# A change to a kernel

A Trainium2 kernel in Tile for eight cores. Each change is traced through the code before it is run; then its result is given, and at the end why.

## The inputs

From the reference program:

~~~python
D_MODEL = 1024
BATCH = 1
SEQ = 512
DEPTH = 1
CONV_DIM = 512
CONV_WIDTH = 3
N_HEADS = 16
N_KV_HEADS = 4
HEAD_DIM = 64
GROUP = N_HEADS // N_KV_HEADS
CMP_LEN = 32
CMP_STRIDE = 16
CMP_HIDDEN = 256
SEL_LEN = 64
SEL_TOP = 16
WINDOW = 512
Q_BLOCK = 64
N_NSA_BRANCHES = 3
D_FF = -(-8 * D_MODEL // (3 * 256)) * 256
EPS = 1e-6
Q_COLS = N_HEADS * HEAD_DIM
KV_COLS = N_KV_HEADS * HEAD_DIM
IN_SIZES = (CONV_DIM, CONV_DIM, CONV_DIM, Q_COLS,
            KV_COLS, KV_COLS, KV_COLS, KV_COLS, KV_COLS, KV_COLS,
            N_NSA_BRANCHES * N_HEADS, D_MODEL, D_MODEL)
IN_COLS = sum(IN_SIZES)
kernel_name = "hybrid_shortconv_nsa_gated_merge"
_drawn_inputs = setup_float32
def setup_float32(seed: int = 0) -> dict:
    key = jax.random.key(0)
    ks = jax.random.split(key, 20)
    L = DEPTH
    nrm = lambda k, shape, fan_in: jax.random.normal(k, shape, jnp.float32) * (fan_in ** -0.5)
    gain = lambda k, shape: 1.0 + 0.05 * jax.random.normal(k, shape, jnp.float32)
    return {
        "x": jax.random.normal(ks[0], (BATCH, SEQ, D_MODEL), jnp.float32),
        "w_in": nrm(ks[1], (L, D_MODEL, IN_COLS), D_MODEL),
        "conv_w": nrm(ks[2], (L, CONV_WIDTH, CONV_DIM), CONV_WIDTH),
        "w_conv_out": nrm(ks[3], (L, CONV_DIM, D_MODEL), CONV_DIM),
        "cmp_pos_k": 0.1 * jax.random.normal(ks[4], (L, CMP_LEN, HEAD_DIM), jnp.float32),
        "cmp_w1_k": nrm(ks[5], (L, CMP_LEN * HEAD_DIM, CMP_HIDDEN), CMP_LEN * HEAD_DIM),
        "cmp_w2_k": nrm(ks[6], (L, CMP_HIDDEN, HEAD_DIM), CMP_HIDDEN),
        "cmp_pos_v": 0.1 * jax.random.normal(ks[7], (L, CMP_LEN, HEAD_DIM), jnp.float32),
        "cmp_w1_v": nrm(ks[8], (L, CMP_LEN * HEAD_DIM, CMP_HIDDEN), CMP_LEN * HEAD_DIM),
        "cmp_w2_v": nrm(ks[9], (L, CMP_HIDDEN, HEAD_DIM), CMP_HIDDEN),
        "w_attn_out": nrm(ks[10], (L, Q_COLS, D_MODEL), Q_COLS),
        "w_o": nrm(ks[11], (L, D_MODEL, D_MODEL), D_MODEL),
        "g_mix": gain(ks[12], (L, D_MODEL)),
        "g_ffn": gain(ks[13], (L, D_MODEL)),
        "w_gate": nrm(ks[14], (L, D_MODEL, D_FF), D_MODEL),
        "w_up": nrm(ks[15], (L, D_MODEL, D_FF), D_MODEL),
        "w_down": nrm(ks[16], (L, D_FF, D_MODEL), D_FF),
        "g_final": gain(ks[17], (D_MODEL,)),
    }
def setup_float32(seed=0):
    import zlib
    import numpy as np
    out = dict(_drawn_inputs(seed))
    spreads = {}
    factors = {'cmp_pos_k': 32.685, 'cmp_pos_v': 3.527}
    for name, (base, spread) in spreads.items():
        noise = np.random.default_rng([zlib.crc32(name.encode()), seed]).standard_normal(out[name].shape)
        drawn = base * np.exp(spread * noise) if base else spread * noise
        out[name] = __import__('jax').numpy.asarray(drawn.astype(out[name].dtype))
    for name, factor in factors.items():
        out[name] = (out[name] * factor).astype(out[name].dtype)
    return out
def setup_inputs():
    return {k: jnp.asarray(v).astype(jnp.bfloat16) for k, v in setup_float32(0).items()}
~~~

## The kernel

This version passes the check below.

~~~python
from concourse import mybir
import concourse.bass as bass
from concourse.masks import make_identity, make_causal_mask
ACT = mybir.ActivationFunctionType
ALU = mybir.AluOpType
AX = mybir.AxisListType
BF = mybir.dt.bfloat16
F32 = mybir.dt.float32
I32 = mybir.dt.int32
ALL8 = ("core_a", "core_b", "hbm")
G8 = [list(range(8))]
EPS = 1e-6
NEG = -1.0e30
def input_shard_spec():
    return {
        "w_gate": (None, None, ALL8),
        "w_up": (None, None, ALL8),
        "w_down": (None, ALL8, None),
    }
def kernel(tc, ins, outs):
    nc = tc.nc
    out = outs[0]
    x = ins["x"]
    win = ins["w_in"]
    PE, DVE, SC, GP, SP = nc.tensor, nc.vector, nc.scalar, nc.gpsimd, nc.sync
    pid = nc.partition_id()
    kvh = pid // 2
    with tc.sbuf_pool(name="cst", bufs=1) as C, tc.sbuf_pool(name="wk", bufs=2) as W, \
            tc.sbuf_pool(name="tiny", bufs=4) as T, \
            tc.psum_pool(name="p2", bufs=2) as P, tc.psum_pool(name="p1", bufs=1) as P1:
        def bank(tag, shape=(128, 512), dt=F32):
            return (P if tag in ("pp", "s", "st") else P1).tile(list(shape), dt, name="b_" + tag, tag=tag)
        xtt = C.tile([128, 4, 1024], BF, name="xtt", tag="xt")
        xt = [xtt[:, t, :] for t in range(4)]
        for t in range(4):
            SP.dma_start(out=xt[t], in_=x[0, 128 * t:128 * (t + 1), :])
        gm = C.tile([8, 128], BF, name="gm")
        gf = C.tile([8, 128], BF, name="gf")
        SP.dma_start(out=gm[:], in_=ins["g_mix"][0, :].rearrange("(k p) -> k p", p=128))
        SP.dma_start(out=gf[:], in_=ins["g_ffn"][0, :].rearrange("(k p) -> k p", p=128))
        def wload(dst, start, n):
            SP.dma_start(out=dst, in_=win[0, :, bass.ds(start, n)].rearrange("(k p) f -> p k f", p=128))
        wq = C.tile([128, 8, 128], BF, name="wq")
        wkk = C.tile([128, 8, 128], BF, name="wkk")
        wvg = C.tile([128, 8, 134], BF, name="wvg")
        wg48 = C.tile([128, 8, 48], BF, name="wg48")
        wcv = C.tile([128, 8, 128], BF, name="wcv")
        wcb = C.tile([128, 8, 128], BF, name="wcb")
        wh = C.tile([128, 8, 64], BF, name="wh")
        wgc = C.tile([128, 8, 128], BF, name="wgc")
        wga = C.tile([128, 8, 128], BF, name="wga")
        wload(wkk[:, :, 0:64], 3072 + kvh * 64, 64)
        wload(wkk[:, :, 64:128], 3584 + kvh * 64, 64)
        wload(wq[:], 1536 + pid * 128, 128)
        wload(wvg[:, :, 0:64], 3328 + kvh * 64, 64)
        wload(wvg[:, :, 64:128], 3840 + kvh * 64, 64)
        wload(wg48[:], 4096, 48)
        wload(wcv[:, :, 0:64], 2560 + kvh * 64, 64)
        wload(wcv[:, :, 64:128], 2816 + kvh * 64, 64)
        wload(wcb[:, :, 0:64], 512 + pid * 64, 64)
        wload(wcb[:, :, 64:128], 0 + pid * 64, 64)
        wload(wh[:], 1024 + pid * 64, 64)
        cw = C.tile([64, 3], BF, name="cw")
        with nc.allow_non_contiguous_dma(reason="192 values"):
            SP.dma_start(out=cw[:], in_=ins["conv_w"][0, :, bass.ds(pid * 64, 64)].rearrange("k c -> c k"))
        wload(wgc[:], 4144 + pid * 128, 128)
        wload(wga[:], 5168 + pid * 128, 128)
        pos = C.tile([32, 128], BF, name="pos")
        SP.dma_start(out=pos[0:16, :], in_=ins["cmp_pos_k"][0].rearrange("(j p) d -> j (p d)", p=2))
        SP.dma_start(out=pos[16:32, :], in_=ins["cmp_pos_v"][0].rearrange("(j p) d -> j (p d)", p=2))
        w1 = [C.tile([128, 16, 256], BF, name=f"w1{n}", tag=f"w1{n}") for n in "kv"]
        w2 = [C.tile([128, 2, 64], BF, name=f"w2{n}") for n in "kv"]
        for i, n in enumerate("kv"):
            SP.dma_start(out=w1[i][:], in_=ins[f"cmp_w1_{n}"][0].rearrange("(j q) f -> q j f", q=128))
            SP.dma_start(out=w2[i][:], in_=ins[f"cmp_w2_{n}"][0].rearrange("(j q) f -> q j f", q=128))
        wco = C.tile([64, 8, 1024], BF, name="wco")
        SP.dma_start(out=wco[:], in_=ins["w_conv_out"][0].rearrange("(r p) f -> p r f", p=64))
        wao = C.tile([128, 8, 1024], BF, name="wao")
        wo = C.tile([128, 8, 1024], BF, name="wo")
        for hf in range(2):
            SP.dma_start(out=wao[:, 4 * hf:4 * hf + 4, :], in_=ins["w_attn_out"][0, 512 * hf:512 * hf + 512, :].rearrange("(r p) f -> p r f", p=128))
        for hf in range(2):
            SP.dma_start(out=wo[:, 4 * hf:4 * hf + 4, :], in_=ins["w_o"][0, 512 * hf:512 * hf + 512, :].rearrange("(r p) f -> p r f", p=128))
        xo = C.tile([128, 512], BF, name="xo")
        xr = x[0].rearrange("(t s a) f -> t s a f", s=8, a=16)
        for hf in range(2):
            for t in range(4):
                SP.dma_start(out=xo[64 * hf + 16 * t:64 * hf + 16 * t + 16, :],
                             in_=xr[t, bass.ds(pid, 1), :, 512 * hf:512 * hf + 512].rearrange("s a f -> (s a) f"))
        wg = C.tile([128, 8, 352], BF, name="wg")
        wu = C.tile([128, 8, 352], BF, name="wu")
        wd = C.tile([128, 3, 1024], BF, name="wd")
        SP.dma_start(out=wg[:], in_=ins["w_gate"][0].rearrange("(k p) f -> p k f", p=128))
        SP.dma_start(out=wu[:], in_=ins["w_up"][0].rearrange("(k p) f -> p k f", p=128))
        SP.dma_start(out=wd[:, 0:2, :], in_=ins["w_down"][0, 0:256, :].rearrange("(k p) f -> p k f", p=128))
        SP.dma_start(out=wd[0:96, 2, :], in_=ins["w_down"][0, 256:352, :])
        gfin = C.tile([128, 512], BF, name="gfin")
        for hf in range(2):
            SP.dma_start(out=gfin[64 * hf:64 * hf + 64, :], in_=ins["g_final"][512 * hf:512 * hf + 512].partition_broadcast(64))
        epst = C.tile([128, 1], F32, name="epst")
        DVE.memset(epst[:], EPS)
        warm = C.tile([128, 1], F32, name="warm")
        SC.activation(warm[:], epst[:], ACT.Sqrt)
        idn = C.tile([128, 128], BF, name="idn")
        make_identity(nc, idn[:])
        cm = C.tile([128, 128], BF, name="cm")
        make_causal_mask(nc, cm[:], mask_val=NEG)
        cmT = C.tile([128, 128], BF, name="cmT")
        GP.memset(cmT[:], 0.0)
        GP.affine_select(out=cmT[:], in_=cmT[:], compare_op=ALU.is_ge, fill=NEG, base=0, pattern=[[1, 128]], channel_multiplier=-1)
        kaug = [C.tile([66, 512], BF, name=f"kaug{b}") for b in range(2)]
        qaug = [C.tile([66, 512], BF, name=f"qaug{h}") for h in range(2)]
        for b in range(2):
            GP.memset(kaug[b][64:66, :], 0.0)
            GP.affine_select(out=kaug[b][64:66, :], in_=kaug[b][64:66, :], compare_op=ALU.not_equal, fill=1.0,
                             base=-b, pattern=[[0, 512]], channel_multiplier=1)
        vaug = C.tile([128, 2, 4, 65], BF, name="vaug")
        GP.memset(vaug[:], 1.0)
        mc = C.tile([128, 4, 32], F32, name="mc")
        GP.memset(mc[:], 0.0)
        GP.affine_select(out=mc[:], in_=mc[:], compare_op=ALU.is_ge, fill=NEG, base=-31, pattern=[[128, 4], [-16, 32]], channel_multiplier=1)
        vcb = C.tile([64, 128], BF, name="vcb")
        GP.memset(vcb[:], 0.0)
        upad = C.tile([64, 514], BF, name="upad")
        GP.memset(upad[:, 0:2], 0.0)
        pairf = C.tile([128, 2, 64], F32, name="pairf")
        GP.memset(pairf[:], 0.0)
        for hh in range(2):
            for h2 in range(2):
                GP.affine_select(out=pairf[:, hh, :], in_=pairf[:, hh, :], compare_op=ALU.not_equal, fill=1.0,
                                 base=-64 * h2, pattern=[[-1, 64]], channel_multiplier=1)
        onesf = C.tile([128, 128], F32, name="onesf")
        GP.memset(onesf[:], 1.0)
        msum = C.tile([128, 4, 64], BF, name="msum")
        GP.memset(msum[:], 0.0)
        for t in range(4):
            for r in range(8):
                GP.affine_select(out=msum[:, t, 16 * t:16 * t + 16], in_=msum[:, t, 16 * t:16 * t + 16], compare_op=ALU.not_equal, fill=1.0,
                                 base=-16 * r, pattern=[[-1, 16]], channel_multiplier=1)
        nT = C.tile([128, 8, 512], BF, name="nT", tag="big0")
        gmT = C.tile([128, 8], F32, name="gmT")
        gfT = C.tile([128, 8], F32, name="gfT")
        posT = C.tile([128, 32], BF, name="posT")
        oT = C.tile([128, 8, 64], BF, name="oT")
        bcv = C.tile([64, 8, 64], BF, name="bcv")
        Gs = C.tile([128, 8, 128], BF, name="Gs")
        oA = C.tile([128, 8, 64], BF, name="oA")
        bA = C.tile([64, 8, 64], BF, name="bA")
        GA = C.tile([128, 8, 128], BF, name="GA")
        perm = lambda ap: ap.rearrange("p (t s a) -> p t s a", t=4, s=8)
        pg = bank("m", (128, 64), BF)
        PE.transpose(pg[:, 0:8], gm[:], idn[0:8, 0:8])
        PE.transpose(pg[:, 8:16], gf[:], idn[0:8, 0:8])
        DVE.tensor_copy(gmT[:], pg[:, 0:8])
        DVE.tensor_copy(gfT[:], pg[:, 8:16])
        for t in range(4):
            ss = T.tile([128, 1], F32, name="ss")
            jk = W.tile([128, 1024], BF, name="jk")
            SC.activation(jk[:], xt[t], ACT.Square, accum_out=ss[:])
            r = T.tile([128, 1], F32, name="r")
            SC.activation(r[:], ss[:], ACT.Sqrt, scale=1.0 / 1024, bias=epst[:])
            DVE.reciprocal(r[:], r[:])
            xn = W.tile([128, 1024], BF, name="xn")
            DVE.tensor_scalar(xn[:], xt[t], r[:], None, op0=ALU.mult)
            pt = bank("pp" if t % 2 else "s", (128, 8, 128), BF)
            for k in range(8):
                PE.transpose(pt[:, k, :], xn[:, 128 * k:128 * k + 128], idn[:])
            DVE.tensor_tensor(nT[:, :, 128 * t:128 * t + 128], pt[:], gmT[:].unsqueeze(2).to_broadcast([128, 8, 128]), op=ALU.mult)
        blk = [C.tile([128, 16, 32], BF, name=f"blk{n}") for n in "kv"]
        gat = C.tile([128, 4, 6], F32, name="gat")
        def proj(w, m):
            ps = bank("pp")
            for k in range(8):
                PE.matmul(ps[0:m, :], lhsT=w[:, k, :], rhs=nT[:, k, :], start=(k == 0), stop=(k == 7))
            return ps
        ps = proj(wkk, 128)
        DVE.tensor_copy(kaug[0][0:64, :], ps[0:64, :])
        SC.copy(kaug[1][0:64, :], ps[64:128, :])
        ps = proj(wq, 128)
        SC.copy(qaug[0][0:64, :], ps[0:64, :])
        DVE.tensor_copy(qaug[1][0:64, :], ps[64:128, :])
        negm = [C.tile([128, 4, 2], BF, name=f"negm{h}") for h in range(2)]
        osum = C.tile([128, 4, 128], F32, name="osum")
        osb = C.tile([128, 4, 128], BF, name="osb")
        def row_max(h):
            mt = T.tile([128, 4, 2], F32, name="mt")
            for t in range(4):
                n = 128 * (t + 1)
                nb = 2 if t < 2 else 1
                for b0 in range(0, 2, nb):
                    s = bank("s", (128, nb, 512 // nb))
                    for bi in range(nb):
                        PE.matmul(s[:, bi, 0:n], lhsT=qaug[h][0:64, n - 128:n], rhs=kaug[b0 + bi][0:64, 0:n], start=True, stop=False)
                        PE.matmul(s[:, bi, n - 128:n], lhsT=idn[:], rhs=cm[:], start=False, stop=True)
                    DVE.tensor_reduce(mt[:, t, b0:b0 + nb], s[:, :, 0:n], axis=AX.X, op=ALU.max)
            DVE.tensor_scalar(negm[h][:], mt[:], -1.0, None, op0=ALU.mult)
            nm = bank("m", (66, 512), BF)
            for t in range(4):
                PE.transpose(nm[64:66, 128 * t:128 * t + 128], negm[h][:, t, :], idn[:])
            SC.copy(qaug[h][64:66, :], nm[64:66, :])
        def branch(h, b, first):
            pts = []
            for j in range(4):
                st = bank("st")
                n = 512 - 128 * j
                PE.matmul(st[:, 0:n], lhsT=kaug[b][:, 128 * j:128 * j + 128], rhs=qaug[h][:, 128 * j:512], start=True, stop=False)
                PE.matmul(st[:, 0:128], lhsT=idn[:], rhs=cmT[:], start=False, stop=True)
                pt = W.tile([128, 512], BF, name=f"pt{j}")
                SC.activation(pt[:, 0:n], st[:, 0:n], ACT.Exp, scale=0.125)
                pts.append(pt)
            o = bank("o", (128, 4, 65))
            for t in range(4):
                for j in range(t + 1):
                    PE.matmul(o[:, t, :], lhsT=pts[j][:, 128 * (t - j):128 * (t - j) + 128], rhs=vaug[:, b, j, :], start=(j == 0), stop=(j == t))
            ir = T.tile([128, 4], F32, name="ir")
            DVE.tensor_scalar(ir[:], o[:, :, 64], 1e-30, None, op0=ALU.max)
            DVE.reciprocal(ir[:], ir[:])
            DVE.tensor_tensor(ir[:], ir[:], gat[:, :, 2 * (b + 1) + h], op=ALU.mult)
            dst = osum[:, :, 64 * h:64 * h + 64]
            if first:
                DVE.tensor_tensor(dst, o[:, :, 0:64], ir[:].unsqueeze(2).to_broadcast([128, 4, 64]), op=ALU.mult)
            else:
                ob = W.tile([128, 4, 64], F32, name="ob")
                DVE.tensor_tensor(ob[:], o[:, :, 0:64], ir[:].unsqueeze(2).to_broadcast([128, 4, 64]), op=ALU.mult)
                DVE.tensor_tensor(dst, dst, ob[:], op=ALU.add)
        row_max(0)
        DVE.tensor_copy(wvg[:, :, 128:134].rearrange("p k (b h) -> p k b h", h=2),
                        wg48[:].rearrange("p k (b h) -> p k b h", h=16)[:, :, :, bass.ds(2 * pid, 2)])
        for t2 in range(2):
            pv = bank("m", (128, 2, 134))
            for t in range(2):
                for k in range(8):
                    tt = 2 * t2 + t
                    PE.matmul(pv[:, t, :], lhsT=nT[:, k, 128 * tt:128 * tt + 128], rhs=wvg[:, k, :], start=(k == 0), stop=(k == 7))
            for b in range(2):
                DVE.tensor_copy(vaug[:, b, 2 * t2:2 * t2 + 2, 0:64], pv[:, :, 64 * b:64 * b + 64])
            SC.activation(gat[:, 2 * t2:2 * t2 + 2, :], pv[:, :, 128:134], ACT.Tanh, scale=0.5)
        DVE.tensor_scalar(gat[:], gat[:], 0.5, 0.5, op0=ALU.mult, op1=ALU.add)
        branch(0, 0, True)
        row_max(1)
        branch(0, 1, False)
        branch(1, 0, True)
        branch(1, 1, False)
        pcb2 = proj(wcb, 128)
        ph = proj(wh, 64)
        hs = C.tile([64, 512], BF, name="hs")
        bs = C.tile([64, 512], BF, name="bs")
        SC.copy(hs[:], ph[0:64, :])
        SC.copy(bs[:], pcb2[64:128, :])
        cwf = C.tile([64, 3], F32, name="cwf")
        DVE.tensor_copy(cwf[:], cw[:])
        DVE.tensor_tensor(upad[:, 2:514], pcb2[0:64, :], hs[:], op=ALU.mult)
        cv = C.tile([64, 512], F32, name="cv")
        DVE.tensor_scalar(cv[:], upad[:, 0:512], cwf[:, 0:1], None, op0=ALU.mult)
        cv2 = C.tile([64, 512], F32, name="cv2")
        DVE.scalar_tensor_tensor(cv2[:], in0=upad[:, 1:513], scalar=cwf[:, 1:2], in1=cv[:], op0=ALU.mult, op1=ALU.add)
        cv3 = C.tile([64, 512], F32, name="cv3")
        DVE.scalar_tensor_tensor(cv3[:], in0=upad[:, 2:514], scalar=cwf[:, 2:3], in1=cv2[:], op0=ALU.mult, op1=ALU.add)
        DVE.tensor_tensor(bcv[:].rearrange("p s (t a) -> p t s a", t=4), perm(cv3[:]), perm(bs[:]), op=ALU.mult)
        for gi, w in enumerate((wgc, wga)):
            ps = proj(w, 128)
            tg = W.tile([128, 512], F32, name="tg")
            SC.activation(tg[:], ps[:], ACT.Tanh, scale=0.5)
            DVE.tensor_scalar(Gs[:, :, 64 * gi:64 * gi + 64].rearrange("p s (t a) -> p t s a", t=4), perm(tg[:]), 0.5, 0.5, op0=ALU.mult, op1=ALU.add)
        with tc.collective(replica_groups=G8, shared_outs=[GA[:], bA[:]], sems=2) as cc:
            s0, s1 = cc.sems
            i0 = cc.remote_dma_broadcast_einops(bA[:], bcv[:], remote_sem=s0, rearrange="R p S f -> S p R f")
            i1 = cc.remote_dma_broadcast_einops(GA[:], Gs[:], remote_sem=s1, rearrange="R p S f -> S p R f")
            cc.wait_inc(s0, i0, acquire=[bA[:]])
            cc.wait_inc(s1, i1, acquire=[GA[:]])
        ps = proj(wcv, 128)
        PE.transpose(pg[:, 32:64], pos[:], idn[0:32, 0:32])
        DVE.tensor_copy(posT[:], pg[:, 32:64])
        for i in range(2):
            src = ps[64 * i:64 * i + 64, :]
            for p in range(2):
                for jj in range(2):
                    ap = src[:, 16 * jj:16 * jj + 496].rearrange("d (n j p) -> d j n p", j=8, p=2)[:, :, :, p]
                    eng = SC.copy if (i + p) % 2 == 0 else DVE.tensor_copy
                    eng(blk[i][64 * p:64 * p + 64, 8 * jj:8 * jj + 8, 0:31], ap)
            DVE.tensor_copy(blk[i][:, :, 31:32], posT[:, 16 * i:16 * i + 16].unsqueeze(2))
        z = C.tile([128, 4, 32], F32, name="z")
        for i in range(2):
            pc = bank("m", (128, 2, 32))
            for hc in range(2):
                for j in range(16):
                    PE.matmul(pc[:, hc, :], lhsT=w1[i][:, j, 128 * hc:128 * hc + 128], rhs=blk[i][:, j, :], start=(j == 0), stop=(j == 15))
            pcb = T.tile([128, 2], F32, name="pcb")
            DVE.tensor_copy(pcb[:], pc[:, :, 31])
            DVE.tensor_tensor(z[:, 2 * i:2 * i + 2, :], pc[:], pcb[:].unsqueeze(2).to_broadcast([128, 2, 32]), op=ALU.add)
        z2 = C.tile([128, 4, 32], F32, name="z2")
        DVE.tensor_tensor(z2[:], z[:], z[:], op=ALU.mult)
        DVE.tensor_scalar(z2[:], z2[:], 0.044715, 1.0, op0=ALU.mult, op1=ALU.add)
        u = C.tile([128, 4, 32], F32, name="u")
        DVE.tensor_tensor(u[:], z2[:], z[:], op=ALU.mult)
        th = C.tile([128, 4, 32], F32, name="th")
        SC.activation(th[:], u[:], ACT.Tanh, scale=0.7978845608028654)
        ge = C.tile([128, 4, 32], BF, name="ge")
        DVE.scalar_tensor_tensor(ge[:], in0=th[:], scalar=1.0, in1=z[:], op0=ALU.add, op1=ALU.mult)
        pk = bank("m", (64, 128))
        for hc in range(2):
            PE.matmul(pk[:, 0:32], lhsT=w2[0][:, hc, :], rhs=ge[:, hc, :], start=(hc == 0), stop=(hc == 1))
        ge2 = C.tile([128, 2, 2, 32], BF, name="ge2")
        for d in range(2):
            DVE.tensor_copy(ge2[:, :, d, :], ge[:, 2:4, :])
        for hc in range(2):
            PE.matmul(pk[:, 64:128], lhsT=ge2[:, hc, :, :].rearrange("p a b -> p (a b)"), rhs=w2[1][:, hc, :], start=(hc == 0), stop=(hc == 1))
        kcm = C.tile([64, 32], BF, name="kcm")
        SC.activation(kcm[:], pk[:, 0:32], ACT.Copy, scale=0.5)
        SC.activation(vcb[0:32, 0:64], pk[0:32, 64:128], ACT.Copy, scale=0.5)
        SC.activation(vcb[32:64, 64:128], pk[32:64, 64:128], ACT.Copy, scale=0.5)
        sc = bank("m", (128, 4, 2, 32))
        for t in range(4):
            for h in range(2):
                PE.matmul(sc[:, t, h, :], lhsT=qaug[h][0:64, 128 * t:128 * t + 128], rhs=kcm[:], start=True, stop=True)
        sm = C.tile([128, 4, 2, 32], F32, name="sm")
        DVE.tensor_tensor(sm[:], sc[:], mc[:].unsqueeze(2).to_broadcast([128, 4, 2, 32]), op=ALU.add)
        mx = C.tile([128, 4, 2], F32, name="mxc")
        DVE.tensor_reduce(mx[:], sm[:], axis=AX.X, op=ALU.max)
        DVE.tensor_scalar(mx[:], mx[:], -1.0e20, None, op0=ALU.max)
        DVE.tensor_tensor(sm[:], sm[:], mx[:].unsqueeze(3).to_broadcast([128, 4, 2, 32]), op=ALU.subtract)
        pce = C.tile([128, 4, 2, 32], BF, name="pce")
        SC.activation(pce[:], sm[:], ACT.Exp, scale=0.125)
        dc = C.tile([128, 4, 2], F32, name="dc")
        DVE.tensor_reduce(dc[:], pce[:], axis=AX.X, op=ALU.add)
        DVE.tensor_scalar(dc[:], dc[:], 1e-30, None, op0=ALU.max)
        ic = C.tile([128, 4, 2], F32, name="ic")
        DVE.reciprocal(ic[:], dc[:])
        DVE.tensor_tensor(ic[:], ic[:], gat[:, :, 0:2], op=ALU.mult)
        pct = bank("m", (64, 512), BF)
        for t in range(4):
            PE.transpose(pct[:, 128 * t:128 * t + 128], pce[:, t].rearrange("p h n -> p (h n)"), idn[:])
        pcs = C.tile([64, 512], BF, name="pcs")
        SC.copy(pcs[:], pct[:])
        oc = bank("o", (128, 4, 2, 64))
        for t in range(4):
            PE.matmul(oc[:, t].rearrange("p h d -> p (h d)"), lhsT=pcs[:, 128 * t:128 * t + 128], rhs=vcb[:], start=True, stop=True)
        obc = C.tile([128, 4, 2, 64], F32, name="obc")
        DVE.tensor_tensor(obc[:], oc[:], ic[:].unsqueeze(3).to_broadcast([128, 4, 2, 64]), op=ALU.mult)
        DVE.tensor_tensor(osb[:], osum[:], obc[:].rearrange("p t h d -> p t (h d)"), op=ALU.add)
        pot = bank("m", (128, 512), BF)
        for t in range(4):
            PE.transpose(pot[:, 128 * t:128 * t + 128], osb[:, t, :], idn[:])
        DVE.tensor_copy(oT[:].rearrange("p s (t a) -> p t s a", t=4), perm(pot[:]))
        SC.activation(warm[:], oT[:, 0, 0:1], ACT.Square)
        SC.activation(warm[:], epst[:], ACT.Sqrt)
        with tc.collective(replica_groups=G8, shared_outs=[oA[:]], sems=1) as cc:
            (s0,) = cc.sems
            i0 = cc.remote_dma_broadcast_einops(oA[:], oT[:], remote_sem=s0, rearrange="R p S f -> S p R f")
            cc.wait_inc(s0, i0, acquire=[oA[:]])
        yc = bank("pp", (128, 8, 64))
        for c in range(8):
            for r in range(8):
                PE.matmul(yc[:, c, :], lhsT=wco[:, r, 128 * c:128 * c + 128], rhs=bA[:, r, :], start=(r == 0), stop=(r == 7))
        m1 = C.tile([128, 8, 64], F32, name="m1")
        DVE.tensor_tensor(m1[:], yc[:], GA[:, :, 0:64], op=ALU.mult)
        mix = C.tile([128, 8, 64], BF, name="mix")
        m2 = C.tile([128, 8, 64], F32, name="m2")
        for ch in range(2):
            ya = bank("s", (128, 4, 64))
            cs = slice(4 * ch, 4 * ch + 4)
            for c in range(4):
                for r in range(8):
                    cc_ = 4 * ch + c
                    PE.matmul(ya[:, c, :], lhsT=wao[:, r, 128 * cc_:128 * cc_ + 128], rhs=oA[:, r, :], start=(r == 0), stop=(r == 7))
            DVE.tensor_tensor(m2[:, cs, :], ya[:], GA[:, cs, 64:128], op=ALU.mult)
            DVE.tensor_tensor(mix[:, cs, :], m1[:, cs, :], m2[:, cs, :], op=ALU.add)
        ph = bank("st")
        for k in range(8):
            for hf in range(2):
                PE.matmul(ph[64 * hf:64 * hf + 64, :], lhsT=mix[:, k, :], rhs=wo[:, k, 512 * hf:512 * hf + 512], start=(k == 0), stop=(k == 7))
        hb = C.tile([128, 512], BF, name="hb")
        DVE.tensor_tensor(hb[:], ph[:], xo[:], op=ALU.add)
        jk2 = C.tile([128, 512], BF, name="jk2")
        ssh = C.tile([128, 1], F32, name="ssh")
        SC.activation(jk2[:], hb[:], ACT.Square, accum_out=ssh[:])
        pnt = bank("s", (128, 4, 2, 64), BF)
        for c in range(4):
            PE.transpose(pnt[:, c].rearrange("p h i -> p (h i)"), hb[:, 128 * c:128 * c + 128], idn[:])
        gh = C.tile([128, 2, 4, 64], BF, name="gh")
        for hf in range(2):
            DVE.tensor_tensor(gh[:, hf], pnt[:, :, hf, :], gfT[:, 4 * hf:4 * hf + 4].unsqueeze(2).to_broadcast([128, 4, 64]), op=ALU.mult)
        dsq = C.tile([128, 64], F32, name="dsq")
        DVE.tensor_scalar(dsq[:], pairf[:, 0, :], ssh[:], None, op0=ALU.mult)
        pss = bank("m", (128, 64))
        PE.matmul(pss[:], lhsT=onesf[:], rhs=dsq[:], start=True, stop=True)
        rr = C.tile([128, 64], F32, name="rr")
        SC.activation(rr[:], pss[:], ACT.Sqrt, scale=1.0 / 1024, bias=epst[:])
        DVE.reciprocal(rr[:], rr[:])
        n2 = [C.tile([128, 4, 64], BF, name=f"n2{i}") for i in range(2)]
        N2 = [C.tile([128, 4, 8, 64], BF, name=f"N2{i}", tag="w1" + "kv"[i]) for i in range(2)]
        for hf in range(2):
            DVE.tensor_tensor(n2[hf][:], gh[:, hf], rr[:].unsqueeze(1).to_broadcast([128, 4, 64]), op=ALU.mult)
        SC.activation(warm[:], rr[:, 0:1], ACT.Silu)
        h32 = C.tile([128, 512], F32, name="h32")
        DVE.tensor_tensor(h32[:], ph[:], xo[:], op=ALU.add)
        hlo = C.tile([128, 512], BF, name="hlo")
        DVE.tensor_tensor(hlo[:], h32[:], hb[:], op=ALU.subtract)
        with tc.collective(replica_groups=G8, shared_outs=[N2[0][:], N2[1][:]], sems=2) as cc:
            for hf in range(2):
                i0 = cc.remote_dma_broadcast_einops(N2[hf][:], n2[hf][:], remote_sem=cc.sems[hf], repeat="R p c f -> S p c R f")
            for hf in range(2):
                cc.wait_inc(cc.sems[hf], i0, acquire=[N2[hf][:]])
        act = C.tile([128, 3, 512], BF, name="act")
        Dtt = C.tile([128, 2, 4, 512], BF, name="Dtt", tag="xt")
        Dt = [Dtt[:, i] for i in range(2)]
        RS = [C.tile([128, 4, 512], BF, name=f"RS{i}") for i in range(2)]
        FA = C.tile([128, 8, 512], BF, name="FA", tag="big0")
        psf = bank("o")
        for hf in range(2):
            for i, src in enumerate((hb, hlo)):
                PE.matmul(psf[64 * hf:64 * hf + 64, :], lhsT=idn[:, 64 * hf:64 * hf + 64], rhs=src[:], start=(i == 0), stop=False)
        gps = [bank("pp"), bank("pp"), bank("s"), bank("s"), bank("st"), bank("st")]
        ms = (128, 128, 96)
        for kh in range(2):
            for j in range(3):
                for g, w in enumerate((wg, wu)):
                    for k in range(4):
                        PE.matmul(gps[2 * j + g][0:ms[j], :], lhsT=w[:, 4 * kh + k, 128 * j:128 * j + ms[j]],
                                  rhs=N2[kh][:, k].rearrange("p r i -> p (r i)"), start=(kh == 0 and k == 0), stop=(kh == 1 and k == 3))
        pr = lambda ap: ap.rearrange("p (s t a) -> p s t a", s=8, t=4)
        for j in range(3):
            m = ms[j]
            sg = W.tile([128, 512], F32, name="sg")
            SC.activation(sg[0:m, :], gps[2 * j][0:m, :], ACT.Silu)
            DVE.tensor_tensor(act[0:m, j, :].rearrange("p (t s a) -> p s t a", t=4, s=8), pr(sg[0:m, :]), pr(gps[2 * j + 1][0:m, :]), op=ALU.mult)
        tags = ["pp", "s", "st", "pp", "s", "st", "pp", "s"]
        for hf in range(2):
            for t in range(4):
                pd = bank(tags[4 * hf + t])
                for j in range(3):
                    PE.matmul(pd[:], lhsT=act[0:ms[j], j, 128 * t:128 * t + 128], rhs=wd[0:ms[j], j, 512 * hf:512 * hf + 512], start=(j == 0), stop=(j == 2))
                (SC.copy if t % 2 else DVE.tensor_copy)(Dt[hf][:, t, :], pd[:])
        SC.activation(warm[:], Dt[1][:, 3, 0:1], ACT.Square)
        SC.activation(warm[:], epst[:], ACT.Sqrt)
        with tc.collective(replica_groups=G8, shared_outs=[RS[0][:], RS[1][:]], sems=2) as cc:
            for hf in range(2):
                i0 = cc.remote_dma_broadcast_einops(RS[hf][:], Dt[hf], remote_sem=cc.sems[hf], rearrange="R (S a) t f -> S (R a) t f")
            for hf in range(2):
                cc.wait_inc(cc.sems[hf], i0, acquire=[RS[hf][:]])
        for hf in range(2):
            for t in range(4):
                PE.matmul(psf[64 * hf:64 * hf + 64, :], lhsT=msum[:, t, :], rhs=RS[hf][:, t, :], start=False, stop=(t == 3))
        FO = C.tile([128, 512], BF, name="FO")
        ssf = C.tile([128, 1], F32, name="ssf")
        SC.activation(jk2[:], psf[:], ACT.Square, accum_out=ssf[:])
        psr = bank("m", (128, 1))
        PE.matmul(psr[:], lhsT=pairf[:].rearrange("p a b -> p (a b)"), rhs=ssf[:], start=True, stop=True)
        rf = C.tile([128, 1], F32, name="rf")
        SC.activation(rf[:], psr[:], ACT.Sqrt, scale=1.0 / 1024, bias=epst[:])
        DVE.reciprocal(rf[:], rf[:])
        DVE.scalar_tensor_tensor(FO[:], in0=psf[:], scalar=rf[:], in1=gfin[:], op0=ALU.mult, op1=ALU.mult)
        with tc.collective(replica_groups=G8, shared_outs=[FA[:]], sems=1) as cc:
            (s0,) = cc.sems
            i0 = cc.remote_dma_broadcast_einops(FA[:], FO[:], remote_sem=s0, repeat="R p f -> S p R f")
            cc.wait_inc(s0, i0, acquire=[FA[:]])
        orr = out[0].rearrange("(t r a) f -> t a r f", t=4, r=8)
        for hf in range(2):
            for t in range(4):
                p0 = 64 * hf + 16 * t
                SP.dma_start(out=orr[t, :, :, 512 * hf:512 * hf + 512], in_=FA[p0:p0 + 16, :, :])
~~~

## The check

Each version is built for the chip and then run in the instruction-level simulator with its race detector on. The run must end, and the outputs must be finite and agree with the reference within bounds. A version can fail by a data race, a semaphore race, a deadlock, NaN or inf, wrong values, a read of memory that it has not written, or a refusal by the build. The simulator fills memory that was never written with NaN and refuses most reads of bytes that still belong to an earlier tile. Tile gives a tile its slot at its first write; tiles of one tag take their slots in the order in which the code first writes them, while other ready work may be reordered; a deadlock over slots is found when the kernel is built.

## Change 1, to the kernel above

~~~diff
--- before.py
+++ after.py
@@ -1,5 +1,6 @@
 from concourse import mybir
 import concourse.bass as bass
+from concourse.libnrt import get_dma_mask_from_physical, logical_to_physical_core_id, PhysicalAddress
 from concourse.masks import make_identity, make_causal_mask
 ACT = mybir.ActivationFunctionType
 ALU = mybir.AluOpType
@@ -401,11 +402,12 @@
                 i0 = cc.remote_dma_broadcast_einops(N2[hf][:], n2[hf][:], remote_sem=cc.sems[hf], repeat="R p c f -> S p c R f")
             for hf in range(2):
                 cc.wait_inc(cc.sems[hf], i0, acquire=[N2[hf][:]])
+        FA = C.tile([128, 8, 512], BF, name="FA", tag="big0")
+        GP.memset(FA[:], 0.0)
         act = C.tile([128, 3, 512], BF, name="act")
         Dtt = C.tile([128, 2, 4, 512], BF, name="Dtt", tag="xt")
         Dt = [Dtt[:, i] for i in range(2)]
         RS = [C.tile([128, 4, 512], BF, name=f"RS{i}") for i in range(2)]
-        FA = C.tile([128, 8, 512], BF, name="FA", tag="big0")
         psf = bank("o")
         for hf in range(2):
             for i, src in enumerate((hb, hlo)):
@@ -452,8 +454,15 @@
         DVE.scalar_tensor_tensor(FO[:], in0=psf[:], scalar=rf[:], in1=gfin[:], op0=ALU.mult, op1=ALU.mult)
         with tc.collective(replica_groups=G8, shared_outs=[FA[:]], sems=1) as cc:
             (s0,) = cc.sems
-            i0 = cc.remote_dma_broadcast_einops(FA[:], FO[:], remote_sem=s0, repeat="R p f -> S p R f")
-            cc.wait_inc(s0, i0, acquire=[FA[:]])
+            for arm in tc.SwitchCoreId([mybir.EngineType.Pool]):
+                me = arm.logical % 8
+                dst = logical_to_physical_core_id(arm.logical - me, arm.node_id_4 & 1, trn_type="TRN2")
+                mask = get_dma_mask_from_physical(arm.pa.phys, dst)
+                pa = PhysicalAddress.from_phys(dst)
+                cc.remote_dma(FA[:, me, :], FO[:], remote_sem=s0, pid=pa.pnc, routing_id=pa.rid, dma_engine_mask=mask)
+                tot = sum(bin(get_dma_mask_from_physical(logical_to_physical_core_id(arm.logical - me + r, arm.node_id_4 & 1, trn_type="TRN2"), dst)).count("1") for r in range(8))
+                if me == 0:
+                    cc.wait_inc(s0, tot, acquire=[FA[:]])
         orr = out[0].rearrange("(t r a) f -> t a r f", t=4, r=8)
         for hf in range(2):
             for t in range(4):
~~~

### Trace

1. The hunks in the diff's order.
 - Import hunk: adds `get_dma_mask_from_physical`, `logical_to_physical_core_id` and `PhysicalAddress`. No buffer is touched.
 - FA hunk: `FA = C.tile([128, 8, 512], BF, name="FA", tag="big0")` moves to just after the N2 collective, and `GP.memset(FA[:], 0.0)` is added. It touches the one slot of tag "big0", shared with `nT`, and the GpSimd queue.
 - Collective hunk: `remote_dma_broadcast_einops(FA[:], FO[:], ...)` and an unconditional `wait_inc` become a Pool-side switch over core ids. Each arm has one `remote_dma` to `FA[:, me, :]`, and the wait exists only where `me == 0`. It touches `FA`, `FO`, `s0`, the destination core and the engine mask.
 - The output loop is unchanged.

2. Slot and space. Does the earlier first write of `FA` collide with `nT`? `nT` is [128, 8, 512] bf16, which is 8 * 512 * 2 = 8192 bytes per partition. `FA` has the same size, so the slot does not grow. The pool has `bufs=1`. The last reader of `nT` is `ps = proj(wcv, 128)`, through `rhs=nT[:, k, :]`. It stands before the compression branch, and the memset stands after the N2 collective. No later line names `nT`. The release of `nT` therefore hangs on matmuls that do not need `FA`, and no cycle over the slot arises. `act`, `Dtt` and `RS` keep their own tags.

3. Legality of the memset. The target is SBUF, bf16, 128 partitions, on GpSimd. The Trainium skill's GPSIMD page lists memset among the engine's operations and bars only PSUM. The operand is legal. In the code, the neighbouring Pool instructions are those of the N2 collective before it and the RS collective after it, and no instruction of theirs reads `FA`.

4. The memset against arriving data. Could core 3's transfer land in core 0's `FA[:, 3, :]` and then be zeroed by a late memset on core 0? On core 0 the memset is a local write to `FA`, and the collective names `shared_outs=[FA[:]]`. A collective issues ready signals that peers wait for, and the signal for `FA` follows the local accesses recorded on that tile. The memset also precedes the RS collective in the code, and core 3 cannot form `FO` before its `RS` has arrived from core 0. That second fact is not an order by itself, since the memset need not precede core 0's RS send in the schedule. The declared `shared_outs` is what carries the order. Whether the lower-level `remote_dma` waits on the ready signal as the einops form does is not printed.

5. The arms by hand. On logical core 0, `me = 0`, `arm.logical - me = 0`, and `dst` is the physical core of logical 0. The send is to itself, `FA[:, 0, :]` from `FO[:]`, with shapes [128, 512] on both sides. `tot` sums the set bits of the masks from sources r = 0 to 7 to `dst`. `cc.wait_inc(s0, tot, acquire=[FA[:]])` is emitted.
 - Core 3: `me = 3`, `dst` is again logical 0's physical core, and the data goes to `FA[:, 3, :]` of core 0. `if me == 0` is false, so no wait is emitted.
 - Core 7: `me = 7`, `FA[:, 7, :]` of core 0, no wait.

6. Does the count match? Each sender's mask is `get_dma_mask_from_physical(arm.pa.phys, dst)`, and the sum rebuilds it from `logical_to_physical_core_id(arm.logical - me + r, ...)`. These agree if `arm.pa.phys` is that same physical id, which the names indicate. The DMA page says each participating engine posts a +1 after its own data has landed. A sum of set bits over eight senders then means all eight slices have landed, because the total cannot be reached with any engine missing. For remote transfers under a mask the Trainium skill does not say more. On this reading the wait on core 0 is met only by the complete set, so neither a short wait nor a hang follows from the printed lines.

7. Missing waits on cores 1 to 7. The removed `cc.wait_inc(s0, i0, acquire=[FA[:]])` ran on every core. Now `s0` on cores 1 to 7 receives no increments, because every `dst` is core 0, and nothing waits on it there. No wait is left without an increment. `FO` is not rewritten after the send, so the absence of a sender-side wait harms no later write.

8. What do cores 1 to 7 hold in `FA` at the output loop? The only local writer is `GP.memset(FA[:], 0.0)`. No peer targets their `FA`: the destination address is computed from `arm.logical - me`, which is 0 for all eight. Their own `FO` slice is not kept locally either, since core 3's single transfer writes core 0's copy. Every byte of `FA` there is 0.0. The read is of written memory, so no NaN and no unwritten read arises.

9. What is then written out? The unchanged loop runs on every core: `SP.dma_start(out=orr[t, :, :, 512 * hf:512 * hf + 512], in_=FA[p0:p0 + 16, :, :])`.
 - First trip, hf=0, t=0: partitions 0 to 15, rows 0 to 127, columns 0 to 511.
 - Middle trip, hf=1, t=0: partitions 64 to 79, columns 512 to 1023.
 - Last trip, hf=1, t=3: partitions 112 to 127, rows 384 to 511.

 Core 0 stores the full normalised result, with row (t, r, a) taken from slot r = me, the same layout as `repeat="R p f -> S p R f"`. Cores 1 to 7 store zeros over all 512 x 1024 elements of their own `out`. There is no guard on the store and no output shard spec that gives `out` to core 0 alone. The passing version broadcast `FA` exactly so that each core stored the full result.

10. Can the zeros be harmless? They are if the comparison reads only core 0's `out`. The lines that choose the compared cores are not printed. The check speaks of the outputs agreeing with the reference, and seven of the eight stored outputs are finite and entirely zero. With RMS-normalised values of order one, zero is far outside any bound.

11. Weighing. The slot reuse, the memset, the count on core 0 and the unmet semaphores all close, with the ready ordering of `remote_dma` resting on the declared `shared_outs`. A builder objection to the one-armed `wait_inc` is possible but not shown. The certain effect on every schedule is zero output on cores 1 to 7. The forecast is finite but wrong values, with a pass left open if core 0 alone is compared.

Verdict before the run: it gives wrong values (chance of passing: 36 in 100).

### Result

The version passed the check.

## Why change 1 passed

A near version read memory that it had not written, or went out of bounds:

~~~text
concourse.bass_interp.WorkerFailure: Worker process crashed during simulation: 2 (exit code 1), 3 (exit code 1), 4 (exit code 1), 5 (exit code 1), 6 (exit code 1), 7 (exit code 1), 8 (exit code 1)
Worker 2 raised RuntimeError: Attempt to read data for sbuf tensor FA_1146 (id: 148) accessed memory that's potentially conflicting with
- nT_343 (line 141, id: 48)
(The other workers' errors are in this exception's `raised`, and on stderr.)
~~~

From that version to this one:

~~~diff
--- before.py
+++ after.py
@@ -403,9 +403,10 @@
             for hf in range(2):
                 cc.wait_inc(cc.sems[hf], i0, acquire=[N2[hf][:]])
+        FA = C.tile([128, 8, 512], BF, name="FA", tag="big0")
+        GP.memset(FA[:], 0.0)
         act = C.tile([128, 3, 512], BF, name="act")
         Dtt = C.tile([128, 2, 4, 512], BF, name="Dtt", tag="xt")
         Dt = [Dtt[:, i] for i in range(2)]
         RS = [C.tile([128, 4, 512], BF, name=f"RS{i}") for i in range(2)]
-        FA = C.tile([128, 8, 512], BF, name="FA", tag="big0")
         psf = bank("o")
         for hf in range(2):
~~~

The place most likely to break is the output loop on the seven cores that no longer receive anything. Every arm's `dst` comes from `arm.logical - me`, the group's first core, so no remote write reaches `FA` elsewhere. Every core still runs `in_=FA[p0:p0 + 16, :, :]`.

`FA` shares the single slot of tag "big0" with `nT`. `GP.memset(FA[:], 0.0)` gives `FA` that slot on every core and fills all 8 × 512 columns, so on those seven cores the loop's reads find `FA`'s own zeros.

The near version lacks that line. Workers 2 to 8 failed, and worker 2's message says that its read of `FA_1146` conflicts with `nT_343`. Seven failures for seven non-receiving cores make worker 1 likely the receiver. The rule, that bytes of an earlier tile may not be read, comes from the check and the message. In the original kernel the broadcast into every core's `FA` protected the same loop.

On the first core, `acquire=[FA[:]]` holds the output loads until `tot`. The other arms announce less, and the join pads them, so they do not hang. The declared `shared_outs=[FA[:]]` is the printed line that can order arriving slices after the memset; the detector reported nothing against that.

The zeros are stored on seven cores, and the run passed, so they were evidently not held against the result.

On a chip. No chip run of this version is shown, and a pass in the simulator leaves that open.

The trace in hindsight. Step 10 went wrong: "seven of the eight stored outputs are finite and entirely zero" was counted as seven failures. It noted that the lines choosing the compared cores are not printed, yet weighed the case as if each core's `out` must hold the result. Step 11 is right that cores 1 to 7 certainly output zeros; its forecast of wrong values from that is what failed.

The printed code pointed the other way. Every send aims at one core, the only announced count stands under `if me == 0`, and the added memset makes the other cores' reads legal. Together these describe a gather in which only the first core's `out` carries the answer. Step 9's remark that the passing version broadcast "exactly so that each core stored the full result" was a guess about purpose.

Step 8 was right: the bytes are written, so no illegal read arises. That is the real reason for the pass on that risk.

Steps 5 to 7 treat `wait_inc` as an emitted wait. By default it executes nothing; later accesses to the acquired buffer wait. Step 7's claim that nothing waits on the other cores omits the join, which pads their count so that the loads after it proceed.

To carry over. When a broadcast becomes a gather to one core, check on the non-receiving cores who writes the buffer's slot before each remaining read. Do not count their stored values as a failure without evidence that they are compared.
